# A change to a kernel

A Trainium2 kernel in raw Bass. Each change is traced through the code before it is run; then its result is given, and at the end why.

## The inputs

From the reference program:

~~~python
D_MODEL = 1024
BATCH = 1
SEQ = 256
DEPTH = 2
HEAD_DIM = 64
ROPE_THETA = 10000.0
GM_HEADS = D_MODEL // 2 // HEAD_DIM
GM_CHUNK = 128
NSA_HEADS = D_MODEL // 2 // HEAD_DIM
NSA_KV = NSA_HEADS // 4
NSA_HPG = NSA_HEADS // NSA_KV
CMP_LEN = 32
CMP_STRIDE = 16
SEL_BLOCK = 64
SEL_TOPN = 8
WINDOW = 512
Q_BLOCK = 128
POOL_WIDTH = D_MODEL // 2
POOL_WINDOWS = (2, 4, 8, 16)
POOL_GROUP = POOL_WIDTH // len(POOL_WINDOWS)
S5_WIDTH = D_MODEL // 2
S5_GROUP_CH = 16
S5_GROUPS = S5_WIDTH // S5_GROUP_CH
S5_STATE = 64
FFN_DIM = ((8 * D_MODEL // 3 + 255) // 256) * 256
N_EVEN = (DEPTH + 1) // 2
N_ODD = DEPTH // 2
GM_W = GM_HEADS * HEAD_DIM
NSA_W = NSA_HEADS * HEAD_DIM
KV_W = NSA_KV * HEAD_DIM
EVEN_SPLITS = (GM_W, GM_W, NSA_W, KV_W, KV_W, KV_W, KV_W, KV_W, KV_W, 3 * NSA_HEADS)
EVEN_IN = sum(EVEN_SPLITS)
EVEN_OUT = GM_W + NSA_W
ODD_IN = POOL_WIDTH + S5_WIDTH
ODD_OUT = POOL_WIDTH + S5_WIDTH
RMS_EPS = 1e-6
LN_EPS = 1e-5
NEG_INF = -1e30
SEL_FORCE = 1e4
def setup_inputs(seed=0):
    out = dict(first_inputs(seed))
    for name, value in second_inputs(seed + 1).items():
        if name != "x":
            out[name + "_2"] = value
    return out
def setup_inputs(seed=0):
    import zlib
    import numpy as np
    out = dict(_drawn_inputs(seed))
    spreads = {}
    factors = {'hgrn_norm_g_2': 21.609, 'swa_sinks_2': 23.381}
    for name, (base, spread) in spreads.items():
        noise = np.random.default_rng([zlib.crc32(name.encode()), seed]).standard_normal(out[name].shape)
        drawn = base * np.exp(spread * noise) if base else spread * noise
        out[name] = __import__('jax').numpy.asarray(drawn.astype(out[name].dtype))
    for name, factor in factors.items():
        out[name] = (out[name] * factor).astype(out[name].dtype)
    return out
~~~

## The kernel

This version passes the check below. Parts that the changes do not touch are left out, as marked.

~~~python
from contextlib import ExitStack, nullcontext
import numpy as np
import concourse.bass as bass
from concourse import mybir
F32 = mybir.dt.float32
ALU = mybir.AluOpType
ACT = mybir.ActivationFunctionType
AX = mybir.AxisListType
P = 128
T = 256
D = 1024
TT = T // P
KD = D // P
# ... lines 14 to 32 left out
        self.sem, self.base = sem, START
# ... lines 34 to 37 left out
        self.sem, self.n = sem, START
# ... lines 39 to 53 left out
def signals(c, *names):
    for n in names:
        if n not in c.sig:
            c.sig[n] = Signal(c.stack.enter_context(c.nc.semaphore(n)))
    return [c.sig[n] for n in names]
def ffn_stage(c, w_gate, w_up, w_down, per_expert, experts=1, mix=None, keep=1.0, add=0.5, ahead=()):
    nc, x, hT, ps = c.nc, c.x, c.hT, c.ps
# ... lines 61 to 87 left out
    with nc.Block() as block:
# ... lines 89 to 105 left out
        def _(act):
            def gate(s, pair, e, step):
                for h in range(2):
                    act.wait_ge(gate_made.sem, step * 2 + (gb + h + 1))
                    act.wait_ge(hidden_made.sem, step * 2 + (hb + h - 3))
                    nc.scalar.activation(silu[2 * s + h], ps[:, 2 * h, 0:T], ACT.Silu).then_inc(silu_made.sem, 1)
# ... lines 112 to 197 left out
        self.sem, self.base = signal.sem, signal.base
        signal.advance(n)
def counted(c, **counts):
# ... lines 201 to 206 stand in the diff
    def sync(self, sp):
        pass
# ... lines 209 to 216 left out
class Rms(Norm):
    def __init__(self, c, gain, order):
        self.c, self.gain, self.order, self.settled = c, gain, order, []
        self.summed, self.biased, self.rooted, self.normed, self.packed, self.high, self.low = counted(
            c, stat_ready=len(order), stat_biased=2, root_ready=2, normed=4, packed=2, input_high=8, input_low=8)
        small = c.small
        self.part = lambda t, q: small[:, 10 + 2 * t + q:11 + 2 * t + q]
# ... lines 224 to 244 left out
        xq, at = self.c.x[:, t, 512 * q:512 * q + 512], 2 * D + 512 * (2 * t + q)
# ... lines 246 to 248 left out
    def vector(self, dve):
# ... lines 250 to 259 left out
        for k in range(KD):
            dve.wait_ge(self.high.sem, self.high.base + k + 1)
# ... lines 262 to 264 left out
    def scalar_start(self, act):
# ... lines 266 to 270 left out
        for t, q in self.order:
            self.wait_x(act, t, q)
            at = 2 * D + 512 * (2 * t + q)
            nc.scalar.activation(c.work[:, at:at + 512], c.x[:, t, 512 * q:512 * q + 512], ACT.Square,
                                 accum_out=self.part(t, q)).then_inc(self.summed.sem, 1)
# ... lines 276 to 280 left out
    def scalar(self, act):
        c, nc = self.c, self.c.nc
        for k in range(KD):
# ... lines 284 to 286 left out
            nc.scalar.activation(by_rows(c.act_high[:, k, :]), self.bank(k), ACT.Copy, scale=self.gain[:, k:k + 1])\
                .then_inc(self.high.sem, 1)
class LayerNorm(Norm):
# ... lines 290 to 295 left out
    def sync(self, sp):
        for n, row in enumerate(self.rows):
            sp.dma_start(self.c.rowbuf[:, n, :], row.partition_broadcast(P)).then_inc(self.loaded.sem, 16)
# ... lines 299 to 318 left out
    def scale(self, dve):
        c, nc, small = self.c, self.c.nc, self.c.small
        for t in range(TT):
            dve.wait_ge(self.rooted.sem, self.rooted.base + self.squares + t + 1)
            c.vchain(dve, nc.vector.reciprocal(small[:, 6 + t:7 + t], small[:, 2 + t:3 + t]))
            for h in range(2):
                at = slice(512 * h, 512 * h + 512)
                nc.vector.tensor_scalar(c.x[:, t, at], self.normed_rows(t)[:, at], self.moments(t)[:, 0:1],
                                        small[:, 6 + t:7 + t], ALU.subtract, ALU.mult).then_inc(self.normed.sem, 1)
    def vector(self, dve):
# ... lines 329 to 332 left out
        def high(k):
            dve.wait_ge(self.made.sem, self.made.base + k + 1)
            nc.vector.tensor_copy(c.act_high[:, k, :], c.cat[:, k, :]).then_inc(self.high.sem, 1)
        def low(k):
            dve.wait_ge(self.high.sem, self.high.base + k + 1)
# ... lines 338 to 370 left out
class FinalLayerNorm(LayerNorm):
# ... lines 372 to 375 left out
        self.part = lambda t, q: c.small[:, 10 + 2 * t + q:11 + 2 * t + q]
# ... lines 377 to 381 left out
        at = slice(512 * q, 512 * q + 512)
# ... lines 383 to 394 left out
    def scale(self, dve):
        c, nc, small = self.c, self.c.nc, self.c.small
        for t in range(TT):
            dve.wait_ge(self.rooted.sem, self.rooted.base + 3 * t + 3)
            c.vchain(dve, nc.vector.reciprocal(small[:, 6 + t:7 + t], small[:, 2 + t:3 + t]))
            for h in range(2):
                at = slice(512 * h, 512 * h + 512)
                nc.vector.tensor_scalar(c.x[:, t, at], self.normed_rows(t)[:, at], self.moments(t)[:, 0:1],
                                        small[:, 6 + t:7 + t], ALU.subtract, ALU.mult).then_inc(self.normed.sem, 1)
    def tensor(self, pe):
        norm_turns(self.c, self, pe, lambda t: self.c.x[:, t, :])
    def scalar_start(self, act):
        c, nc = self.c, self.c.nc
        for t in range(TT):
            for q in range(2):
                self.wait_x(act, t, q)
                at = D * t + 512 * q
                nc.scalar.activation(c.work[:, at:at + 512], c.x[:, t, 512 * q:512 * q + 512], ACT.Square,
                                     accum_out=self.part(t, q)).then_inc(self.rooted.sem, 1)
            act.wait_ge(self.summed.sem, self.summed.base + t + 1)
# ... lines 415 to 421 stand in the diff
            for k in range(4 * h, 4 * h + 4):
# ... lines 423 to 428 stand in the diff
    def scalar(self, act):
# ... lines 430 to 436 left out
class Ahead:
# ... lines 438 to 444 left out
        self.high, self.low = signals(c, "weight_high_made", "weight_low_dve")
    def sync(self, sp, low_counts):
        for n in range(2):
            sp.wait_ge(self.low.sem, low_counts[n])
            sp.dma_start(self.c.raw[self.raws[n]][:, 0:self.width], self.sources[n]).then_inc(self.loaded[n].sem, 16)
    def scalar(self, act, n):
        c, w = self.c, slice(0, self.width)
        act.wait_ge(self.loaded[n].sem, self.counts[n])
        c.nc.scalar.activation(c.weight_high[:, self.slots[n], w], c.raw[self.raws[n]][:, w], ACT.Copy).then_inc(self.high.sem, 1)
    def vector(self, dve, high_count):
        c, w = self.c, slice(0, self.width)
        dve.wait_ge(self.high.sem, high_count)
        c.nc.vector.tensor_tensor(c.weight_low[:, self.low_slot, w], c.raw[self.raws[0]][:, w],
                                  c.weight_high[:, self.slots[0], w].bitcast(F32), ALU.subtract).then_inc(self.low.sem, 1)
# ... lines 459 to 463 left out
def split_ffn_stage(c, norm, next_norm, w_gate, w_up, w_down, keep=1.0, add=0.5, then=None, tables=None, aside=None):
    nc, x, ps = c.nc, c.x, c.ps
# ... lines 466 to 474 left out
    high, low, made, silu_made, hidden_made, hidden_high, hidden_low, summed, added = signals(
# ... lines 476 to 486 left out
    gate = [c.work[:, T * (4 + h):T * (5 + h)] for h in range(2)]
    rise = [c.work[:, T * (6 + h):T * (7 + h)] for h in range(2)]
    halves = lambda bank: ps[:, bank, :].rearrange("p (s t) -> p t s", s=2)
    next_norm.x_at = lambda t, q, sem=added.sem, base=added.base: (sem, base + 2 * t + q + 1)
# ... lines 491 to 509 left out
    after = Step(G // 2, 0)
    first, second = [(0, 0, 0, 0), (1, 1, 1, 0)], (2, 0, 2, 0)
    with nullcontext(c.block) as block:
# ... lines 513 to 534 left out
        def _(act):
            def make_high(u, done=None):
                number, _, third, turn = u
                act.wait_ge(loaded[third].sem, turn * 16 + (lb[third] + 16))
                if done is not None:
                    act.wait_ge(made.sem, done)
                nc.scalar.activation(highs[third], raws[third], ACT.Copy).then_inc(high.sem, 1)
            def silus(n):
                for h in range(2):
                    act.wait_ge(gate_made.sem, n * 2 + (gate_made.base + h + 1))
                    act.wait_ge(hidden_made.sem, n * 2 + (db + h - 1))
                    nc.scalar.activation(silu[h], gate[h], ACT.Silu).then_inc(silu_made.sem, 1)
# ... lines 547 to 575 left out
        def _(dve):
            def make_low(u, done=None):
                number, half, third, _ = u
                dve.wait_ge(high.sem, number + (hb + 1))
                if done is not None:
                    dve.wait_ge(made.sem, done)
                nc.vector.tensor_tensor(lows[half], raws[third], highs[third].bitcast(F32), ALU.subtract).then_inc(low.sem, 1)
# ... lines 583 to 624 left out
            if aside is not None:
                pieces = aside.vector(dve)
# ... lines 627 to 656 left out
        def _(pe):
            def split(u):
                number, half, third, _ = u
                pe.wait_ge(low.sem, number + (wb + 1))
                return highs[third], lows[half]
            def across(u, n, bank, fresh=False, last_first=False):
                freed, count = (gate_made, gate_made.base) if bank == 0 else (rise_made, rise_made.base)
                w = [m.rearrange("p (k f) -> p k f", k=KD) for m in split(u)]
                part = lambda k, h, low: w[low][:, k, P * h:P * h + P]
                if fresh:
                    for k in range(KD):
                        pe.wait_ge(norm.low.sem, norm.low.base + k + 1)
                        for h in range(2):
                            if k < KD - 1:
                                both_parts(c, 2 * h + bank, part(k, h, 0), k)
                            high_part(c, 2 * h + bank, part(k, h, 1), k)
                    for h in range(2):
                        both_parts(c, 2 * h + bank, part(KD - 1, h, 0), KD - 1).then_inc(made.sem, 1)
                    return
                for h in range(2):
                    pe.wait_ge(freed.sem, n * 2 + (count + h - 1))
                    both_parts(c, 2 * h + bank, part(0, h, 0), 0)
                    for k in range(KD):
                        high_part(c, 2 * h + bank, part(k, h, 1), k)
                    for k in range(1, KD):
                        last = both_parts(c, 2 * h + bank, part(k, h, 0), k)
                    last.then_inc(made.sem, 3 if h == 1 and last_first else 1)
# ... lines 684 to 744 left out
def even_stage(c, norm, next_norm, units, e, then):
    nc, ps, x, seg = c.nc, c.ps, c.x, c.seg
# ... lines 747 to 751 left out
    made, taken, taken_dve, high, low, added, x_half = signals(
        c, "product_made", "product_taken", "product_taken_dve", "weight_high_made", "weight_low_dve", "x_added", "x_half_final")
    next_norm.x_at = lambda t, q, half=x_half, rows=taken_dve, at=(x_half.base, taken_dve.base): (
        (rows.sem, at[1] + 3 + q) if t else (half.sem, at[0] + q + 1))
# ... lines 756 to 761 left out
    scored, read, biased, exped, factored, weighted, probs, probs_taken, attended, att_high, att_low = signals(
# ... lines 763 to 783 left out
    S = [c.work[:, 1024 * b:1024 * b + 1024].rearrange("p (a k) -> p a k", a=4) for b in range(3)]
# ... lines 785 to 790 left out
    with nullcontext(c.block) as block:
# ... lines 792 to 810 left out
        def _(pe):
            def split(n):
                pe.wait_ge(low.sem, low.base + n + 1)
                return [m[:, 0:width(n)] for m in (highs[n % 3], lows[n % 2])]
            def project(n):
# ... lines 816 to 819 left out
                for i in range(KD):
# ... lines 821 to 823 left out
                    for a in range(2):
                        part = slice(P * a, P * a + P)
# ... lines 826 to 972 left out
        def _(act):
            def make_high(n):
                w = slice(0, width(n))
                act.wait_ge(loaded[n % 3].sem, loaded[n % 3].base + 16 * (n // 3 + 1))
                if n >= 3:
                    act.wait_ge(made.sem, made.base + n - 2)
                nc.scalar.activation(highs[n % 3][:, w], raws[n % 3][:, w], ACT.Copy).then_inc(high.sem, 1)
# ... lines 980 to 1056 left out
        def _(dve):
            link = lambda ins: c.vchain(dve, ins)
            def make_low(n):
                w = slice(0, width(n))
                dve.wait_ge(high.sem, high.base + n + 1)
                if n >= 2:
                    dve.wait_ge(made.sem, made.base + n - 1)
                nc.vector.tensor_tensor(lows[n % 2][:, w], raws[n % 3][:, w], highs[n % 3][:, w].bitcast(F32), ALU.subtract)\
                    .then_inc(low.sem, 1)
# ... lines 1066 to 1294 left out
        for part in ln2:
# ... lines 1296 to 1306 left out
        for part in parts:
# ... lines 1308 to 1320 left out
        for _ in range(7):
# ... lines 1322 to 1401 left out
GATE, VALUE, ODD_UNITS = 6, 7, 10
INSERTED = {0: 1, 3: 2, 6: 3, 11: 4, 13: 5}
POOLED, MIXED = 8, 9
def odd_stage(c, norm, next_norm, units, operators, weights, scale, b_in, decay, phases, readout, skip, then):
    nc, ps, x = c.nc, c.ps, c.x
# ... lines 1407 to 1411 left out
    made, taken, taken_dve, high, low, x_half = signals(
        c, "product_made", "product_taken", "product_taken_dve", "weight_high_made", "weight_low_dve", "x_half_final")
    next_norm.x_at = lambda t, q, half=x_half, rows=taken_dve, at=(x_half.base, taken_dve.base): (
        (rows.sem, at[1] + 3 + q) if t else (half.sem, at[0] + q + 1))
    driven, rotated, scanned, unrotated, read, y_made, y_high, y_low = signals(
# ... lines 1417 to 1432 left out
    gate = c.work[:, 0:1024].rearrange("p (m t) -> p m t", m=4)
# ... lines 1434 to 1436 left out
    quarter = lambda bank, m: ps[:, bank + m // 2, T * (m % 2):T * (m % 2) + T]
    read_of = lambda m: quarter(4, m)
    pair = lambda m, n: m[:, 2 * n:2 * n + 2, :]
    with nullcontext(c.block) as block:
# ... lines 1441 to 1447 left out
        def _(pe):
            def split(n):
                pe.wait_ge(low.sem, low.base + n + 1)
                return highs[n % 3], lows[n % 2]
            def project(n):
# ... lines 1453 to 1455 left out
                for k in range(KD):
# ... lines 1457 to 1459 left out
                    for a in range(2):
                        part = slice(P * a, P * a + P)
# ... lines 1462 to 1481 left out
            def out(n, bank):
                first = 0 if n < GATE else 4
# ... lines 1484 to 1558 left out
        def _(act):
            def make_high(n):
                act.wait_ge(loaded[n % 3].sem, loaded[n % 3].base + 16 * (n // 3 + 1))
                if n >= 3:
                    act.wait_ge(made.sem, made.base + n - 2)
                nc.scalar.activation(highs[n % 3], raws[n % 3], ACT.Copy).then_inc(high.sem, 1)
# ... lines 1565 to 1601 left out
            nc.scalar.activation(gate, ps[:, 2:4, :].rearrange("p b (a t) -> p (b a) t", a=2), ACT.Sigmoid)\
                .then_inc(taken.sem, 1)
# ... lines 1604 to 1611 left out
        def _(dve):
            link = lambda ins: c.vchain(dve, ins)
            def make_low(n):
                dve.wait_ge(high.sem, high.base + n + 1)
                if n >= 2:
                    dve.wait_ge(made.sem, made.base + n - 1)
                nc.vector.tensor_tensor(lows[n % 2], raws[n % 3], highs[n % 3].bitcast(F32), ALU.subtract).then_inc(low.sem, 1)
# ... lines 1619 to 1651 left out
            def y_split(i):
                dve.wait_ge(y_high.sem, y_high.base + i + 1)
                nc.vector.tensor_tensor(pair(c.hidden_low, i), pair(y, i), pair(c.hidden_high, i).bitcast(F32),
                                        ALU.subtract).then_inc(y_low.sem, 1)
# ... lines 1656 to 1660 left out
            def glu_product(i):
                dve.wait_ge(taken.sem, taken.base + 5)
                dve.wait_ge(made.sem, made.base + VALUE + 1)
                nc.vector.tensor_tensor(pair(g, i), one(6 + i), pair(gate, i), ALU.mult).then_inc(glu_made.sem, 1)
            def glu_split(i):
                dve.wait_ge(glu_high.sem, glu_high.base + i + 1)
                nc.vector.tensor_tensor(c.act_low[:, 4 + 2 * i:6 + 2 * i, :], pair(g, i),
                                        c.act_high[:, 4 + 2 * i:6 + 2 * i, :].bitcast(F32), ALU.subtract).then_inc(glu_low.sem, 1)
# ... lines 1669 to 1752 left out
    for first, end, at in ((RQ, HF, 0), (HF, HQ, 16), (HQ, HI, 12), (HI, RG, 20), (RG, GA, 8), (HGATE, SQ, 24),
                           (SQ, GB, 28), (GC, SO, 42)):
# ... lines 1755 to 1760 left out
    for first, gate, out in ((GA, 34, 0), (GB, 38, 4)):
# ... lines 1762 to 1765 left out
    for branch, first in enumerate((GA, GB)):
# ... lines 1767 to 1769 left out
def mixer_stage(c, norm, next_norm, layer, decay, rotation, cos, sin, causal, reset, mask, sinks, raw_bounds, bound, rest, norm_gain, then):
    nc, ps, d, seg = c.nc, c.ps, c.dram, c.seg
# ... lines 1772 to 1776 left out
    made, taken, taken_dve, high, low, added = signals(
# ... lines 1778 to 1790 left out
    sw_scored, read, biased, sw_exped, factored, weighted, probs, probs_taken, attended, output = signals(
# ... lines 1792 to 1804 left out
    gate, held, ours, sw_out = c.gates, (c.held_high, c.held_low), (c.act_high, c.act_low), seg[:, 0:8]
# ... lines 1806 to 1813 left out
    next_norm.x_at = lambda t, q, half=x_half, rows=taken_dve, at=(x_half.base, taken_dve.base + UNITS - scalar_count(UNITS - 1)): (
        (half.sem, at[0] + 1) if t == 0 and q == 3 else (rows.sem, at[1] - 3 + q))
    def wait_taken(eng, u):
        if by_scalar(u):
            eng.wait_ge(taken.sem, taken.base + scalar_count(u))
# ... lines 1819 to 1837 left out
    S = [c.work[:, 1024 * b:1024 * b + 1024].rearrange("p (a k) -> p a k", a=4) for b in range(3)]
# ... lines 1839 to 1843 left out
    PASSES = 8
    scale = HD ** -0.5
    with nullcontext(c.block) as block:
        @block.sync
        def _(sp):
            norm.sync(sp)
            for u in range(2, UNITS):
                sp.wait_ge(low.sem, low.base + u - 1)
                sp.dma_start(raws[u % 2], weight_unit(d, layer, u)).then_inc(loaded[u % 2].sem, 16)
                if u == SK + 3:
                    wait_taken(sp, SK)
                    sp.dma_start(seg[0:HD, 30:32, :], seg[HD:P, 28:30, :]).then_inc(swapped.sem, 16)
# ... lines 1856 to 1864 stand in the diff
            def product(u):
# ... lines 1866 to 1871 left out
                for k in range(KD):
# ... lines 1873 to 1879 left out
                    for a in range(2):
                        part = slice(P * a, P * a + P)
# ... lines 1882 to 1986 left out
            def sw_attend(n):
# ... lines 1988 to 1997 left out
                last.then_inc(attended.sem, 1)
# ... lines 1999 to 2031 left out
        def _(act):
            def make_high(u):
                act.wait_ge(loaded[u % 2].sem, loaded[u % 2].base + 16 * (u // 2 + 1))
                if u >= 3:
                    act.wait_ge(made.sem, made.base + u - 2)
                nc.scalar.activation(weight_high[u % 3], raws[u % 2], ACT.Copy).then_inc(high.sem, 1)
            def unload(u):
                act.wait_ge(made.sem, made.base + u + 1)
                take = lambda dst, func=ACT.Copy: nc.scalar.activation(dst, region(u), func).then_inc(taken.sem, 1)
                half_tanh = lambda dst: nc.scalar.activation(dst, region(u), ACT.Tanh, scale=0.5).then_inc(taken.sem, 1)
# ... lines 2042 to 2245 left out
        def _(dve):
            link = lambda ins: c.vchain(dve, ins)
            def make_low(u):
                dve.wait_ge(high.sem, high.base + u + 1)
                if u >= 2:
                    dve.wait_ge(made.sem, made.base + u - 1)
                nc.vector.tensor_tensor(weight_low[u % 2], raws[u % 2], weight_high[u % 3].bitcast(F32),
                                        ALU.subtract).then_inc(low.sem, 1)
# ... lines 2254 to 2302 left out
            def ret_split(i):
                dve.wait_ge(cat_high.sem, cat_high.base + i + 1)
                nc.vector.tensor_tensor(held[1][:, 2 * i:2 * i + 2, :], o_ret[:, 2 * i:2 * i + 2, :],
                                        held[0][:, 2 * i:2 * i + 2, :].bitcast(F32), ALU.subtract).then_inc(cat_low.sem, 1)
# ... lines 2307 to 2361 left out
            def hg_split(i):
                dve.wait_ge(cat_high.sem, cat_high.base + 4 + i + 1)
                nc.vector.tensor_tensor(held[1][:, 2 * i:2 * i + 2, :], O[i // 2][:, 2 * (i % 2):2 * (i % 2) + 2, :],
                                        held[0][:, 2 * i:2 * i + 2, :].bitcast(F32), ALU.subtract).then_inc(cat_low.sem, 1)
            def sw_bias(n):
# ... lines 2367 to 2379 left out
                nc.vector.tensor_tensor(st(n, 2), sink, st(n, 0), ALU.subtract).then_inc(biased.sem, 1)
# ... lines 2381 to 2384 left out
            def sw_split(i):
                dve.wait_ge(cat_high.sem, cat_high.base + 8 + i + 1)
                nc.vector.tensor_tensor(held[1][:, 2 * i:2 * i + 2, :], sw_out[:, 2 * i:2 * i + 2, :],
                                        held[0][:, 2 * i:2 * i + 2, :].bitcast(F32), ALU.subtract).then_inc(cat_low.sem, 1)
            def merged_split(i):
                dve.wait_ge(merged_high.sem, merged_high.base + i + 1)
                nc.vector.scalar_tensor_tensor(out=ours[1][:, 2 * i:2 * i + 2, :], in0=c.merged[:, 2 * i:2 * i + 2, :],
                                               scalar=0.5, in1=ours[0][:, 2 * i:2 * i + 2, :].bitcast(F32), op0=ALU.mult,
                                               op1=ALU.subtract).then_inc(merged_low.sem, 1)
# ... lines 2394 to 2449 left out
        def _(pool):
# ... lines 2451 to 2462 left out
            for i in range(4):
# ... lines 2464 to 2466 left out
                nc.gpsimd.tensor_tensor(o, o, gate[i % 2], ALU.mult).then_inc(gated.sem, 1)
# ... lines 2468 to 2493 left out
    for s in (added, hg_scored, hg_turned, masked, driven, drive_taken, stated, hg_made, hg_kept,
              hg_square, sums_taken, hg_scaled, sw_scored, read, biased, sw_exped, factored, weighted, probs, probs_taken,
              attended, output):
# ... lines 2497 to 2502 left out
    if first_layer:
# ... lines 2504 to 2510 stand in the diff
        self.above, self.equal = square(128), square(256)
        self.column = lambda n: w[:, 400 + 2 * n:402 + 2 * n]
# ... lines 2513 to 2526 stand in the diff
            for n, row in enumerate(last_rows):
                sp.dma_start(c.rowbuf[:, n, :], row.partition_broadcast(P)).then_inc(more_gains.sem, 16)
        @block.vector
        def _(dve):
# ... lines 2531 to 2541 left out
            dve.wait_ge(logits_made.sem, logits_made.base + 1)
# ... lines 2543 to 2546 left out
            link(V.tensor_tensor(choice.equal, other, own, ALU.is_equal))
            link(V.tensor_tensor(choice.equal, choice.equal, lower.unsqueeze(1).to_broadcast([P, TT, E, E]), ALU.mult))
            link(V.tensor_tensor(choice.above, choice.above, choice.equal, ALU.add))
            link(V.tensor_reduce(choice.rank, choice.above, axis=AX.X, op=ALU.add))
            V.tensor_scalar(one, choice.rank, 0.0, None, ALU.is_equal)
            link(V.tensor_scalar(two, choice.rank, 1.0, None, ALU.is_equal))
            V.tensor_tensor(r.chosen, one, two, ALU.add).then_inc(chosen_made.sem, 1)
            link(V.tensor_tensor(choice.tmp, one, two, ALU.subtract))
# ... lines 2555 to 2561 stand in the diff
            dve.wait_ge(placed.sem, placed.base + 2)
            link(V.tensor_copy(r.place, ps[:, 2, 0:2 * E].rearrange("p (t e) -> p t e", t=TT)))
        @block.scalar
        def _(act):
            norm.scalar_start(act)
            norm.take(act, c.hT)
            for h in range(2):
# ... lines 2569 to 2575 stand in the diff
        def _(pe):
            norm.tensor(pe)
            for k in range(KD):
                pe.wait_ge(unloaded.sem, unloaded.base + k + 1)
                for t in range(TT):
# ... lines 2581 to 2586 stand in the diff
            last.then_inc(placed.sem, 1)
            nc.tensor.matmul(ps[:, 2, 0:E], earlier, r.chosen[:, 0], start=True, stop=True)
            nc.tensor.matmul(ps[:, 2, E:2 * E], earlier, r.chosen[:, 1], start=True, stop=False)
            nc.tensor.matmul(ps[:, 2, E:2 * E], c.ones, r.chosen[:, 0], start=False, stop=True).then_inc(placed.sem, 1)
# ... lines 2591 to 2601 stand in the diff
    link(V.tensor_scalar(s(3), s(2), 1.0, None, ALU.add))
    link(V.reciprocal(s(4), s(3)))
    link(V.tensor_tensor(s(5), s(2), s(4), ALU.mult))
    for t in range(TT):
        link(V.tensor_scalar(choice.tmp[:, t], choice.two[:, t], s(5)[:, t:t + 1], None, ALU.mult))
        link(V.scalar_tensor_tensor(out=r.weight[:, t], in0=choice.one[:, t], scalar=s(4)[:, t:t + 1], in1=choice.tmp[:, t],
                                    op0=ALU.mult, op1=ALU.add))
def weights_stage(c, r, choice):
# ... lines 2610 to 2615 left out
    nc, ps = c.nc, c.ps
# ... lines 2617 to 2639 left out
class MoeUnits:
# ... lines 2641 to 2648 left out
        self.high, self.low, self.used = signals(c, "moe_unit_high", "moe_unit_low_dve", "moe_parts_used")
        flat = lambda m: m.rearrange("p s n -> p (s n)")
        self.parts = flat(c.weight_high[:, 0:2]), flat(c.weight_low)
    def gate(self, n, j):
        return (6 * n - 2 if n else 0) + j
# ... lines 2654 to 2658 left out
        at = HALF * ((2 * u + h) % 4)
# ... lines 2660 to 2664 left out
    def make_high(self, act, u):
        raw = self.c.slots[u % 6]
        act.wait_ge(self.loaded[u % 6].sem, self.loaded[u % 6].base + 16 * (u // 6 + 1))
        for h in range(2):
            if u >= 2:
# ... lines 2670 to 2678 stand in the diff
                .then_inc(self.low.sem, 1)
def experts_stage(c, r, iota, units, keep, choice):
    nc, ps, x, E = c.nc, c.ps, c.x, EXPERTS
    STEPS = units.steps
# ... lines 2683 to 2692 stand in the diff
    parts_of = lambda e: [m[:, :, SLOTS * (e % 2):SLOTS * (e % 2) + SLOTS] for m in pairs[e // 2 % 2]]
    columns = lambda bank: ps[:, bank, :].rearrange("p (k s) -> p k s", k=4)
    pair_columns = lambda bank: ps[:, bank, :].rearrange("p (k s) -> p k s", k=2)
# ... lines 2696 to 2703 stand in the diff
        def _(sp):
            for u in range(MOE_UNITS_AHEAD, len(units.sources)):
# ... lines 2706 to 2708 left out
        def _(pe):
            mm = nc.tensor.matmul
            def gather(p, piece, bank):
# ... lines 2712 to 2718 stand in the diff
                        last = mm(pair_columns(bank)[:, k, :], c.x_parts[part][:, t, at:at + P],
                                  c.picks[:, t, 2 * (p % 2):2 * (p % 2) + 2, :].rearrange("p e s -> p (e s)"),
                                  start=(k == 0 and t == 0), stop=(k == 1 and t == TT - 1), skip_group_check=True)
                last.then_inc(gathered.sem, 1)
# ... lines 2723 to 2730 left out
            def side(n):
# ... lines 2732 to 2739 left out
                else:
                    gather(e // 2 + 1, 4 * (e % 2) + m - 1, 0)
            def side_taken(n):
                e, m = n // PER, n % PER
                if m == 0:
                    pe.wait_ge(given_taken.sem, given_taken.base + e + 1)
# ... lines 2746 to 2756 stand in the diff
                        k = first + 2 * h + i
                        last = three_passes(nc, ps[:, bank, :], [m[:, k, :] for m in parts_of(e)], [m[:, i, :] for m in w],
                                            k == 0, k == KD - 1)
                    last.then_inc(used.sem, 1)
            def gate(n):
                if n:
# ... lines 2763 to 2771 stand in the diff
                for j in range(2):
                    across(units.up(n, j), 4 * j, n // PER, 1)
            def turn(n):
                pe.wait_ge(hidden_made.sem, hidden_made.base + n + 1)
                for i in range(4):
                    last = nc.tensor.transpose(ps[:, 1, P * i:P * i + P], hidden[:, P * i:P * i + P], c.ident)
                last.then_inc(turned.sem, 1)
            def down(n):
                e, m = n // PER, n % PER
                pe.wait_ge(hidden_low.sem, hidden_low.base + n + 1)
                if m == 0 and e:
                    pe.wait_ge(y_low.sem, y_low.base + 2 * e)
# ... lines 2784 to 2793 left out
            def combine(e):
                pe.wait_ge(given_taken.sem, given_taken.base + e + 1)
                for q in range(2):
                    pe.wait_ge(y_low.sem, y_low.base + 2 * e + q + 1)
                    for t in range(TT):
                        for n, y in enumerate((c.y_high, c.y_low)):
                            last = mm(ps[:, 4 + 2 * t + q, :], c.given[:, e % 2, P * t:P * t + P],
                                      y[:, 512 * q:512 * q + 512], start=(e == 0 and n == 0), stop=(e == E - 1 and n == 1),
# ... lines 2802 to 2810 stand in the diff
                turn(n)
                if n + 1 < STEPS:
                    gate(n + 1)
                    if n % PER == 0 and n:
                        combine(n // PER - 1)
# ... lines 2816 to 2819 left out
        @block.scalar
# ... lines 2821 to 2827 stand in the diff
                act.wait_ge(given.sem, given.base + e + 1)
# ... lines 2829 to 2838 left out
            def take_outputs(e):
                act.wait_ge(used.sem, used.base + 2 * units.down(PER * e + PER - 1, 1) + 2)
# ... lines 2841 to 2849 stand in the diff
            for n in range(STEPS):
                e, m = n // PER, n % PER
                if n + 1 < STEPS:
                    units.make_high(act, units.gate(n + 1, 0))
                    if m == 0 and e:
                        take_outputs(e - 1)
                    units.make_high(act, units.gate(n + 1, 1))
# ... lines 2857 to 2874 left out
        def _(dve):
            def pick(e):
                for t in range(TT):
                    last = nc.vector.tensor_scalar(c.picks[:, t, e % 4, :], iota, r.place[:, t, e:e + 1], r.chosen[:, t, e:e + 1],
# ... lines 2879 to 2885 stand in the diff
                dve.wait_ge(silu_made.sem, silu_made.base + n + 1)
# ... lines 2887 to 2894 left out
            def split_outputs(e):
                for q in range(2):
                    dve.wait_ge(y_high.sem, y_high.base + 2 * e + q + 1)
                    at = slice(512 * q, 512 * q + 512)
                    nc.vector.scalar_tensor_tensor(out=c.y_low[:, at], in0=ps[:, 2 + q, :], scalar=weight_of(e),
                                                   in1=c.y_high[:, at].bitcast(F32), op0=ALU.mult, op1=ALU.subtract)\
# ... lines 2901 to 2917 stand in the diff
                if n + 1 < STEPS:
                    units.make_low(dve, units.gate(n + 1, 0))
                    if m == 0 and e:
                        split_outputs(e - 1)
                    units.make_low(dve, units.gate(n + 1, 1))
                    make_hidden_low(n)
                    units.make_low(dve, units.up(n + 1, 0))
# ... lines 2925 to 2938 left out
            for q in range(2):
                for t in range(TT):
                    dve.wait_ge(combined.sem, combined.base + 2 * q + t + 1)
# ... lines 2942 to 2948 left out
def moe_stage(c, norm, last_rows, router, lower, earlier, iota):
# ... lines 2950 to 2956 left out
    units = MoeUnits(c, *weights, EXPERTS * G // 2)
    choice = Choice(c)
# ... lines 2959 to 2969 left out
def second_layer(c, layer, norms):
# ... lines 2971 to 2985 left out
    else:
        moe_stage(c, norms[1], (d["ln_ffn_g"][1], d["ln_ffn_b"][1]), router, lower, t[:, 3760:3888], t[:, 3888:4016])
def make_norms(c):
# ... lines 2989 to 2991 left out
    norms = [Rms(c, c.gains[:, KD * n:KD * n + KD], by_half if n in (2, 5) else by_row[0:2] if n == 0 else by_row) for n in range(6)]
    norms.append(FinalLayerNorm(c, (d["ln_in_g"], d["ln_in_b"]), columns(0), c.vtm[:, 0, :]))
# ... lines 2994 to 2999 stand in the diff
    loads = [(c.x, c.dram["x"].rearrange("o (t p) d -> p (o t) d", p=P)), (c.ident, c.dram["c_ident"]),
             (c.gains, c.dram["l_gains"])]
    loaded, = signals(c, "first_loaded")
    homes = c.raw_order[0:2]
    weights = signals(c, *("weights_loaded%d" % r for r in homes))
# ... lines 3005 to 3077 left out
SIGNALS = ("stat_ready stat_biased x_half_final root_ready normed packed unloaded gains_loaded "
# ... lines 3079 to 3087 left out
           "logits_made logit_diff_made logit_exp_made mix_spread chosen_made placed moe_picked moe_gathered "
           "moe_taken moe_loaded0 moe_loaded1 moe_loaded2 moe_loaded3 moe_loaded4 moe_loaded5 moe_unit_high "
           "moe_unit_low_dve moe_parts_used moe_silu_made moe_hidden_made moe_hidden_turned moe_hidden_high "
           "moe_hidden_low moe_combined input_high input_low weight_high_made weight_low_dve s_silu_made s_gate_summed s_up_summed "
           "s_hidden_made s_hidden_high s_hidden_low s_summed product_taken_dve merged_added hg_gated cat_high "
# ... lines 3093 to 3099 stand in the diff
        c.bytes = c.bytes + int(np.prod(shape)) * 4
        return c.stack.enter_context(nc.sbuf_tensor(name, [P, *shape], F32))[...]
# ... lines 3102 to 3104 left out
    c.x = sb("x", TT, D)
    c.ring = sb("ring", 2, KD * GW)
    c.work = sb("work", 4096)
# ... lines 3108 to 3110 left out
    c.ident = sb("ident", P)
# ... lines 3112 to 3121 left out
    part = lambda n, *shape: c.stack.enter_context(nc.sbuf_tensor(n, [P, *shape], mybir.dt.float32r))[...]
    c.act = part("act_parts", KD, 2, T)
    c.act_high, c.act_low = c.act[:, :, 0, :], c.act[:, :, 1, :]
    c.weight_high, c.weight_low = part("weight_high", 3, KD * GW), part("weight_low", 2, KD * GW)
    c.ps = c.stack.enter_context(nc.psum_tensor("ps", [P, 8, 512], F32))[...]
def enter_phase(c, phase):
    c.phase.close()
    c.phases += 1
    tensor = lambda name, dtype, *shape: c.phase.enter_context(
        c.nc.sbuf_tensor("%s_%d" % (name, c.phases), [P, *shape], dtype))[...]
# ... lines 3132 to 3144 left out
    c.x_parts = tensor("x_high", F32R, TT, D), tensor("x_low", F32R, TT, D)
# ... lines 3146 to 3148 left out
    c.y_high, c.y_low = tensor("y_high", F32R, D), tensor("y_low", F32R, D)
def program(nc, dram, stages):
    with ExitStack() as stack:
# ... lines 3152 to 3162 left out
        norms = make_norms(c)
# ... lines 3164 to 3330 left out
~~~

## The check

Each version is built for the chip and then run in the instruction-level simulator with its race detector on. The run must end, and the outputs must be finite and agree with the reference within bounds. A version can fail by a data race, a semaphore race, a deadlock, NaN or inf, wrong values, a read of memory that it has not written, or a refusal by the build. The simulator fills memory that was never written with NaN and refuses most reads of bytes that still belong to an earlier tile.

## Change 1, to the kernel above

~~~diff
--- before.py
+++ after.py
@@ -201,6 +201,7 @@
     return [Counted(signals(c, name)[0], n) for name, n in counts.items()]
 class Norm:
     x_at = None
+    fill, fill_behind = 0, 0
     def wait_x(self, eng, t, q):
         if self.x_at is not None:
             eng.wait_ge(*self.x_at(t, q))
@@ -415,7 +416,11 @@
             nc.scalar.activation(c.small[:, 2 + t:3 + t], c.small[:, t:t + 1], ACT.Sqrt).then_inc(self.rooted.sem, 1)
 def by_rows(m):
     return m.rearrange("p (a t) -> p a t", a=TT)
+def run_on(c, bank, count):
+    for _ in range(count):
+        c.nc.tensor.matmul(c.ps[:, bank, :], c.act_high[:, 0, 0:P], c.act[:, 0, :, :].rearrange("p a t -> p (a t)"), start=True, stop=True)
 def norm_turns(c, norm, pe, rows):
+    run_on(c, 3, norm.fill)
     for t in range(TT):
         for h in range(2):
             pe.wait_ge(norm.normed.sem, norm.normed.base + 2 * t + h + 1)
@@ -423,6 +428,7 @@
                 last = c.nc.tensor.transpose(norm.bank(k)[:, t, :], rows(t)[:, P * k:P * k + P], c.ident)
             if t == TT - 1:
                 last.then_inc(norm.packed.sem, 1)
+    run_on(c, 3, norm.fill_behind)
 class Rows:
     def __init__(self, norm):
         self.norm = norm
@@ -1856,9 +1862,6 @@
                     sp.dma_start(seg[HD:P, 30:32, :], seg[0:HD, 28:30, :]).then_inc(swapped.sem, 16)
             if ahead is not None:
                 ahead.sync(sp, [low.base + UNITS - 1, low.base + UNITS])
-            else:
-                sp.wait_ge(attended.sem, attended.base + PASSES)
-                next_norm.sync(sp)
         @block.tensor
         def _(pe):
             norm.tensor(pe)
@@ -2504,7 +2507,7 @@
         bound_made.advance(1)
 class Choice:
     def __init__(self, c):
-        w = c.work[:, 2 * D:3 * D]
+        w = c.work
         pair = lambda o: w[:, o:o + 16].rearrange("p (t e) -> p t e", t=TT)
         square = lambda o: w[:, o:o + 128].rearrange("p (t e f) -> p t e f", t=TT, e=EXPERTS)
         self.logits, self.rank, self.one, self.two, self.tmp = (pair(16 * n) for n in range(5))
@@ -2513,14 +2516,15 @@
 def route_stage(c, norm, last_rows, router, lower, earlier, r, units, choice):
     nc, ps, x, small, E = c.nc, c.ps, c.x, c.small, EXPERTS
     packed, unloaded, gains, scaled, more_gains = norm.packed, norm.made, norm.loaded, norm.scaled, signals(c, "gains_loaded")[0]
-    logits_made, diff_made, exp_made, chosen_made, placed, x_parts, x_lows = signals(
-        c, "logits_made", "logit_diff_made", "logit_exp_made", "chosen_made", "placed", "moe_x_high", "moe_x_low")
+    logits_made, diff_made, exp_made, chosen_made, placed, x_parts = signals(
+        c, "logits_made", "logit_diff_made", "logit_exp_made", "chosen_made", "placed", "moe_x_high")
     logits, one, two = choice.logits, choice.one, choice.two
     s = choice.column
     with nullcontext(c.block) as block:
         @block.sync
         def _(sp):
             norm.wait_x(sp, 1, 3)
+            norm.sync(sp)
             for u in range(MOE_UNITS_AHEAD):
                 units.load(sp, u)
             sp.wait_ge(scaled.sem, scaled.base + 4)
@@ -2555,7 +2559,6 @@
             link(V.tensor_tensor(choice.tmp, choice.tmp, logits, ALU.mult))
             link(V.tensor_reduce(s(0), choice.tmp, axis=AX.X, op=ALU.add))
             V.tensor_scalar(s(1), s(0), -1.0, None, ALU.mult).then_inc(diff_made.sem, 1)
-            split_rows(c, dve, x_parts, x_lows, 0)
             dve.wait_ge(placed.sem, placed.base + 1)
             link(V.tensor_reduce(s(5)[:, 0:1], ps[:, 3, 0:E], axis=AX.X, op=ALU.max))
             link(V.tensor_copy(r.most, s(5)[0:1, 0:1]))
@@ -2569,7 +2572,6 @@
                 act.wait_ge(scaled.sem, scaled.base + 2 * h + 2)
                 xh = slice(512 * h, 512 * h + 512)
                 nc.scalar.activation(c.x_parts[0][:, :, xh], x[:, :, xh], ACT.Copy).then_inc(x_parts.sem, 1)
-            units.make_high(act, 0)
             act.wait_ge(diff_made.sem, diff_made.base + 1)
             nc.scalar.activation(s(2), s(1), ACT.Exp).then_inc(exp_made.sem, 1)
         @block.tensor
@@ -2581,6 +2583,7 @@
                     last = nc.tensor.matmul(ps[:, t, 0:E], c.hT[:, k, P * t:P * t + P], router[:, k, :], start=(k == 0),
                                             stop=(k == KD - 1))
             last.then_inc(logits_made.sem, 1)
+            run_on(c, 3, 12)
             pe.wait_ge(chosen_made.sem, chosen_made.base + 1)
             for t in range(TT):
                 last = nc.tensor.matmul(ps[:, 3, 0:E], c.ones, r.chosen[:, t], start=(t == 0), stop=(t == TT - 1))
@@ -2591,11 +2594,6 @@
     for sig in (logits_made, diff_made, exp_made, chosen_made):
         sig.advance(1)
     placed.advance(2)
-def split_rows(c, dve, high, low, h):
-    dve.wait_ge(high.sem, high.base + h + 1)
-    at = slice(512 * h, 512 * h + 512)
-    c.nc.vector.tensor_tensor(c.x_parts[1][:, :, at], c.x[:, :, at], c.x_parts[0][:, :, at].bitcast(F32), ALU.subtract)\
-        .then_inc(low.sem, 1)
 def weigh_choice(c, dve, r, choice):
     V, s = c.nc.vector, choice.column
     link = lambda ins: c.vchain(dve, ins)
@@ -2670,9 +2668,9 @@
                 act.wait_ge(self.used.sem, self.used.base + 2 * (u - 2) + h + 1)
             self.c.nc.scalar.activation(self.half(u, h)[0], raw[:, HALF * h:HALF * h + HALF], ACT.Copy)\
                 .then_inc(self.high.sem, 1)
-    def make_low(self, dve, u, halves=(0, 1)):
+    def make_low(self, dve, u):
         raw = self.c.slots[u % 6]
-        for h in halves:
+        for h in range(2):
             dve.wait_ge(self.high.sem, self.high.base + 2 * u + h + 1)
             high, low = self.half(u, h)
             self.c.nc.vector.tensor_tensor(low, raw[:, HALF * h:HALF * h + HALF], high.bitcast(F32), ALU.subtract)\
@@ -2683,10 +2681,10 @@
     PER = STEPS // E
     used = units.used
     (picked, gathered, taken, taken_low, given, given_taken, silu_made, hidden_made, turned, hidden_high, hidden_low,
-     y_high, y_low, combined, x_parts, x_lows) = signals(
+     y_high, y_low, combined, x_parts) = signals(
         c, "moe_picked", "moe_gathered", "moe_taken", "moe_taken_low", "moe_given", "moe_given_taken", "moe_silu_made",
         "moe_hidden_made", "moe_hidden_turned", "moe_hidden_high", "moe_hidden_low", "moe_output_high",
-        "moe_output_low", "moe_combined", "moe_x_high", "moe_x_low")
+        "moe_output_low", "moe_combined", "moe_x_high")
     silu, hidden = c.work[:, 0:512], c.work[:, 512:1024]
     PAIRS = E // 2
     pairs = [(c.act_high, c.act_low), (c.more_high, c.more_low)]
@@ -2696,8 +2694,6 @@
     gate_done = lambda n: used.base + 2 * units.gate(n, 1) + 2
     up_done = lambda n: used.base + 2 * units.up(n, 1) + 2
     weight_of = lambda e: c.slot_weight[:, e:e + 1]
-    def gathered_at(p, part, quarter):
-        return gathered.base + 8 * p + (4 * part + quarter if p else 2 * quarter + part) + 1
     with nc.Block() as block:
         @block.sync
         @when(c, "sync")
@@ -2712,7 +2708,7 @@
                 part, quarter = piece // 4, piece % 4
                 pe.wait_ge(picked.sem, picked.base + 2 * p + 2)
                 if part:
-                    pe.wait_ge(x_lows.sem, x_lows.base + quarter // 2 + 1)
+                    pe.wait_ge(x_parts.sem, x_parts.base + 3)
                 for k in range(2):
                     at = 256 * quarter + P * k
                     for t in range(TT):
@@ -2746,11 +2742,8 @@
                 elif m <= 4 and e // 2 + 1 < PAIRS:
                     by = taken_low if e % 2 else taken
                     pe.wait_ge(by.sem, by.base + 4 * (e // 2 + 1) + m)
-            def across(u, first, e, bank, pieces=None):
+            def across(u, first, e, bank):
                 for h in range(2):
-                    if pieces is not None:
-                        pe.wait_ge(taken.sem, taken.base + pieces + first // 2 + h + 1)
-                        pe.wait_ge(taken_low.sem, taken_low.base + pieces + first // 2 + h + 1)
                     pe.wait_ge(units.low.sem, units.low.base + 2 * u + h + 1)
                     w = [m.rearrange("p (k f) -> p k f", k=2) for m in units.half(u, h)]
                     for i in range(2):
@@ -2763,9 +2756,11 @@
                     pe.wait_ge(silu_made.sem, silu_made.base + n)
                 if n >= 2:
                     side_taken(n - 2)
-                pieces = 4 * (n // (2 * PER)) if n % (2 * PER) == 0 else None
+                if n % (2 * PER) == 0:
+                    pe.wait_ge(taken.sem, taken.base + 4 * (n // (2 * PER)) + 4)
+                    pe.wait_ge(taken_low.sem, taken_low.base + 4 * (n // (2 * PER)) + 4)
                 for j in range(2):
-                    across(units.gate(n, j), 4 * j, n // PER, 0, pieces)
+                    across(units.gate(n, j), 4 * j, n // PER, 0)
             def up(n):
                 if n:
                     pe.wait_ge(hidden_low.sem, hidden_low.base + n)
@@ -2802,9 +2797,8 @@
                                       skip_group_check=True)
                         if e == E - 1:
                             last.then_inc(combined.sem, 1)
-            for quarter in range(4):
-                gather(0, quarter, quarter)
-                gather(0, 4 + quarter, 4 + quarter)
+            for piece in range(8):
+                gather(0, piece, piece)
             gate(0)
             up(0)
             for n in range(STEPS):
@@ -2821,7 +2815,7 @@
         @when(c, "scalar")
         def _(act):
             def take_gathered(p, quarter, bank):
-                act.wait_ge(gathered.sem, gathered_at(p, 0, quarter))
+                act.wait_ge(gathered.sem, gathered.base + 8 * p + quarter + 1)
                 nc.scalar.activation(pairs[p % 2][0][:, 2 * quarter:2 * quarter + 2, :], pair_columns(bank), ACT.Copy)\
                     .then_inc(taken.sem, 1)
             def take_given(e):
@@ -2841,9 +2835,10 @@
                 for q in range(2):
                     nc.scalar.activation(c.y_high[:, 512 * q:512 * q + 512], ps[:, 2 + q, :], ACT.Copy, scale=weight_of(e))\
                         .then_inc(y_high.sem, 1)
-            units.make_high(act, 1)
+            units.make_high(act, 0)
             for quarter in range(4):
                 take_gathered(0, quarter, quarter)
+            units.make_high(act, 1)
             units.make_high(act, units.up(0, 0))
             units.make_high(act, units.up(0, 1))
             make_silu(0)
@@ -2879,7 +2874,7 @@
                                                    ALU.is_equal, ALU.mult)
                 last.then_inc(picked.sem, 1)
             def take_gathered(p, quarter, bank):
-                dve.wait_ge(gathered.sem, gathered_at(p, 1, quarter))
+                dve.wait_ge(gathered.sem, gathered.base + 8 * p + quarter + 5)
                 nc.vector.tensor_copy(pairs[p % 2][1][:, 2 * quarter:2 * quarter + 2, :], pair_columns(bank))\
                     .then_inc(taken_low.sem, 1)
             def make_hidden(n):
@@ -2901,17 +2896,15 @@
                         .then_inc(y_low.sem, 1)
             pick(0)
             pick(1)
-            split_rows(c, dve, x_parts, x_lows, 1)
-            take_gathered(0, 0, 4)
-            take_gathered(0, 1, 5)
-            units.make_low(dve, 0, (0,))
-            take_gathered(0, 2, 6)
-            units.make_low(dve, 0, (1,))
-            take_gathered(0, 3, 7)
+            dve.wait_ge(x_parts.sem, x_parts.base + 2)
+            nc.vector.tensor_tensor(c.x_parts[1], c.x, c.x_parts[0].bitcast(F32), ALU.subtract).then_inc(x_parts.sem, 1)
+            weigh_choice(c, dve, r, choice)
+            units.make_low(dve, 0)
+            for quarter in range(4):
+                take_gathered(0, quarter, 4 + quarter)
             units.make_low(dve, 1)
             units.make_low(dve, units.up(0, 0))
             units.make_low(dve, units.up(0, 1))
-            weigh_choice(c, dve, r, choice)
             make_hidden(0)
             for n in range(STEPS):
                 e, m = n // PER, n % PER
@@ -2994,6 +2987,8 @@
     norms.append(LayerNorm(c, (d["ln_mix_g"][0], d["ln_mix_b"][0]), columns(1), 4))
     norms.append(LayerNorm(c, (d["ln_ffn_g"][0], d["ln_ffn_b"][0]), columns(2)))
     norms.append(LayerNorm(c, (d["ln_mix_g"][1], d["ln_mix_b"][1]), columns(3), 4))
+    for norm, fill in zip(norms[1:], (6, 8, 6, 6, 8, 31, 9, 14, 9)):
+        norm.fill, norm.fill_behind = fill, 3
     return norms
 def start_stage(c, first):
     nc = c.nc
@@ -3093,7 +3088,7 @@
            "cat_low merged_high merged_low weights_loaded2 unit_made x_added rows_scaled cmp_filled cmp_shifted "
            "cmp_kept cmp_ready k_swapped gm_masked gm_made gm_high gm_low s5_high s5_low "
            "pool_high pool_low glu_made glu_high glu_low moe_x_high moe_taken_low moe_given moe_given_taken "
-           "moe_output_high moe_output_low moe_x_low ").split()
+           "moe_output_high moe_output_low ").split()
 def allocate(c):
     nc = c.nc
     def sb(name, *shape):
~~~

### Trace

1. Hunks in order.
- `Norm` gains `fill, fill_behind = 0, 0`.
- New `run_on` issues `count` matmuls into PSUM bank 3. The stationary is `c.act_high[:, 0, 0:P]` and the moving operand is `c.act[:, 0, :, :]`. `norm_turns` calls it before and after the transposes.
- The mixer's sync block loses `attended` wait plus `next_norm.sync`; `route_stage` gains `norm.sync(sp)`.
- `Choice` moves from work columns 2048.. to 0...
- `moe_x_low` and `split_rows` go; `moe_x_high` now counts to 3.
- `units.make_high(act, 0)` moves from route to experts.
- Route's PE queue gets `run_on(c, 3, 12)`.
- `make_low` loses `halves`; `across` loses `pieces`; the gather order becomes 0..7, with matching counts on ACT and DVE.
- `weigh_choice` moves before `make_low(dve, 0)`.
- `make_norms` gives norms 1 to 9 fills of 6, 8, 6, 6, 8, 31, 9, 14, 9 and `fill_behind` 3.
- `SIGNALS` loses one name.

2. Operands of `run_on`. `c.act` is `[P, KD, 2, T]`, so the moving operand is 2 × 256 = 512 columns and the output is 512 fp32, exactly one 2 KiB bank. The stationary is 128 columns. Both are float32r. Shapes and memories are legal. `start=True, stop=True` overwrites, so nothing accumulates.

3. Are the bytes of `act` written before the first fill? The zip starts at `norms[1:]`, so norm 0 keeps zero. Norm 0's own high and low writes would precede norm 1 if norm 0 runs first; `start_stage` and the stage list are left out. No printed line shows an unwritten read.

4. Route stage gather counts. PE runs pieces 0..7 and each increments `gathered` by 1. ACT for quarter 0 waits base+1 and for quarter 3 base+4. DVE for quarter 0 waits base+5 and for quarter 3 base+8. Part is `piece // 4`, so pieces 4..7 are the low part in banks 4..7. For a later p, `gathered.base + 8 * p + quarter + 5` matches the same numbering. These agree.

5. `moe_x_high`. ACT in route increments it to 1 and 2. DVE in experts waits for 2, subtracts, and increments to 3; PE waits for 3 before piece 4. Each value has one ordered path. Pieces 0..3 wait only for `picked`; the high rows come from the earlier route block, and the `with nc.Block()` of experts follows it. That part is as before and the change does not alter it.

6. Can experts' start deadlock? ACT does `make_high(0)`, which for u < 2 waits only for the load. DVE picks, subtracts, runs `weigh_choice`, then `make_low(0)` waits high 1 and 2, which ACT supplies first. DVE `take_gathered` waits 5..8, which PE supplies once `x_parts` is 3. ACT takes quarters, then makes unit 1 high. `gate(0)` waits `taken` 4 and `taken_low` 4, then the lows of units 0 and 1. Unit 2's high waits `used`, which gate(0) supplies. There is no cycle.

7. `Choice` now overlaps `silu = c.work[:, 0:512]`. `column(n)` starts at 400 and the squares span 128..384, all within 512. Is `weigh_choice` done before `make_silu(0)` writes? ACT's silu follows PE's gate(0), which needs `taken_low` 4. DVE issues those copies after `weigh_choice`, whose operations are each passed to `link`, so the final reads have been waited on. The move before `make_low(0)` therefore closes the new overlap. Against the norm's use of work, the logits are written only after `logits_made`, which follows all eight `unloaded` counts; normalised rows are read by DVE earlier. The exact home of `normed_rows` is left out.

8. `norm.sync` in route. It comes after `norm.wait_x(sp, 1, 3)`, so x is final and the mixer has consumed its `rowbuf` neighbours. Afterwards SP waits `scaled` 4, reached from DVE after statistics; nothing the row loads need is behind SP. No deadlock appears, and `attended` is implied by final x.

9. Route's twelve matmuls into bank 3. They follow the logits, whose loop waited `unloaded` for k = 0..7, so the transposed banks have been taken. They precede `ps[:, 3, 0:E]` on PE, and DVE reads bank 3 only after `placed` 1. `act_high` is next written in experts by ACT after `gathered`. This call is ordered, apart from what may still write `act` in route, where the norm takes into `c.hT`.

10. `fill_behind`: three matmuls after the transposes. In `norm_turns`, for t = 1, h = 0, `last.then_inc(norm.packed.sem, 1)` makes `packed` 1; h = 1 makes it 2. The three matmuls come after both increments and carry no increment. They read all of `c.act[:, 0]`, high and low.

11. Who writes those bytes next? For Rms, `nc.scalar.activation(by_rows(c.act_high[:, k, :]), self.bank(k), ACT.Copy, ...)` with k = 0 writes exactly `act_high[:, 0]`. Its source is the transposed bank, so its wait should be on `packed`; lines 284 to 286 are left out. An increment of a transpose cannot cover a matmul issued later. For the write to be ordered after the fills it would have to wait for something PE signals later. The next PE signal is `made` in `across` or `project`, but that waits `norm.low` k = 0, which itself depends on this write. So no later PE increment could be waited for without a deadlock. The pair is unordered: PE reads `act_high[:, 0]` while ACT may write it. With `packed` 1 fired before the h = 1 transposes, ACT may well write first or in the middle.

12. Does LayerNorm escape? `high(k)` on DVE waits `made` and writes `c.act_high[:, k, :]`; `made` comes from unloads of the transposed banks. The same argument applies, again with no PE signal after the fills. The low writes to `act_low[:, 0]` are equally open.

13. The leading fills write bank 3 before any `normed` wait, so a previous stage's ACT or DVE read of bank 3 could overlap. In the odd stage `gate` reads `ps[:, 2:4]`, but earlier than its last products; the last banks are left out. Possible, not established. The values in bank 3 are discarded, so results would stay finite and right unless bank 3 still holds live data.

14. Weighing. The MoE reshuffle closes on its counts. The first open access is the `fill_behind` read of `act[:, 0]` against the norm's own write of `act_high[:, 0]`, first at the first norm with a nonzero fill. It is independent of schedule as an ordering gap. The Trainium skill's overview page says separate engines are ordered only by semaphores. The forecast is a data race, with unseen waits the remaining doubt.

Verdict before the run: it fails with a data race (chance of passing: 23 in 100).

### Result

The version failed with a data race.

~~~text
RaceCondition: Single-core race (core 0)
WRITE(act_parts) without proper synchronization with prior op READ(act_parts) which is PE instruction #1009, but this WRITE is only synchronized with PE instructions through #1006.
Prior Instruction I-1458 :  PE Matmult out=[dt.float32@ps_set+1536:[[4096, 128], [1, 512]]] in=[dt.float32r@act_parts_set:[[4096, 128], [1, 512]], dt.float32r@act_parts_set:[[4096, 128], [1, 128]]] start_tensor_calc=True stop_tensor_calc=True tile_size=(128, 128) tile_position=(0, 0) 
Current Instruction I-2394 : ACT Activation wait:S[packed]>=12 out=[dt.float32r@act_parts_set:[[4096, 128], [1, 256]]] in=[dt.float32@ps_set+2048:[[4096, 128], [512, 2], [1, 128]], 0, dt.float32@gains_fm_set+8:[[48, 128], [1, 1]], 0] func=ActivationFunctionType.Copy  update:S[input_high]++1
~~~

## Trying a fix

Steps 10 and 11 found it: #1006 is the last wait-covered PE instruction and #1009 the third `fill_behind` matmul; ACT waits `packed` 12, which no trailing fill raises. `run_on` needs operands nobody rewrites: `c.ident`, already used by the transposes, so the fills still run behind `packed`.

~~~diff
--- before.py
+++ after.py
@@ -419,5 +419,5 @@
 def run_on(c, bank, count):
     for _ in range(count):
-        c.nc.tensor.matmul(c.ps[:, bank, :], c.act_high[:, 0, 0:P], c.act[:, 0, :, :].rearrange("p a t -> p (a t)"), start=True, stop=True)
+        c.nc.tensor.matmul(c.ps[:, bank, 0:P], c.ident, c.ident, start=True, stop=True)
 def norm_turns(c, norm, pe, rows):
     run_on(c, 3, norm.fill)
~~~

All fills then read only the identity, which earlier transposes already read, so neither the high nor the low write of `act` meets a trailing fill. Each fill writes 128 fp32 columns of bank 3 and keeps its place and count. The remaining risk is bank 3 itself: at a later norm a leading fill may overwrite it while left-out code of the preceding stage still reads it. The reported norm's leading fills drew no complaint. Chance of passing: 66 in 100.

The patched version failed with a data race.

~~~text
PsumBankConflict: PSUM bank conflict (core 0): PE WRITE(ps) and the earlier DVE READ(ps) both use PSUM bank 3, partitions 0-31, and nothing orders them: the earlier instruction is DVE instruction #278 and engine PE is only synchronized with DVE instructions through #274. Two engines may not access one 2048-byte PSUM bank within the same 32-partition quadrant at the same time, reads included and whether or not their bytes overlap (here partitions 0-127 on DVE and 0-127 on PE): the bank is one single-ported RAM per partition and the hardware does not arbitrate. On trn2 the NEFF runs to completion and NRT reports TRAINIUM_NC_ERROR_TYPE_PSUM_COLLISION (NRT_EXEC_COMPLETED_WITH_ERR, code 1004), a colliding read can return corrupted data and a colliding Activation or DVE write is mostly dropped; measured for every pairing of a PE write, an Activation read or write and a DVE read or write in one block, clean across quadrants and across banks. Order the two with a semaphore wait, or put them on different banks. (neuron-cc's scheduler fences such pairs, in a pass concourse does not run; Tile s
~~~

### A second try, on top of the first

The first try cured the `act_parts` race; a fault it hid now shows. A PE write into bank 3 is synchronised with DVE only through #274, while DVE #278 reads that bank; the message is cut at its end. Step 13 held this possible: `run_on(c, 3, norm.fill)` stands before every `normed` wait, so PE may still be behind the previous stage's sums into `x`, likely the read named. A repair must supply the end of those reads. `x_at` names it: the final waits are q = 1 for both row tiles after the FFN, even and odd stages, and q = 3 after the mixer, as `norm.wait_x(sp, 1, 3)` shows. Both tiles are awaited because their semaphores can differ. Waiting for `normed` instead would take the leading fills out of the time of the statistics.

~~~diff
--- before.py
+++ after.py
@@ -202,5 +202,5 @@
 class Norm:
     x_at = None
-    fill, fill_behind = 0, 0
+    fill, fill_behind, last = 0, 0, 1
     def wait_x(self, eng, t, q):
         if self.x_at is not None:
@@ -421,4 +421,7 @@
         c.nc.tensor.matmul(c.ps[:, bank, 0:P], c.ident, c.ident, start=True, stop=True)
 def norm_turns(c, norm, pe, rows):
+    if norm.fill:
+        for t in range(TT):
+            norm.wait_x(pe, t, norm.last)
     run_on(c, 3, norm.fill)
     for t in range(TT):
@@ -1818,4 +1821,5 @@
     def scalar_count(u):
         return sum(by_scalar(n) for n in range(u + 1))
+    next_norm.last = 3
     next_norm.x_at = lambda t, q, half=x_half, rows=taken_dve, at=(x_half.base, taken_dve.base + UNITS - scalar_count(UNITS - 1)): (
         (half.sem, at[0] + 1) if t == 0 and q == 3 else (rows.sem, at[1] - 3 + q))
~~~

The leading fills now follow the final `x` signals, so DVE reads that feed `x` precede them, and the later `normed` waits need the same sums, so no new cycle is expected. The risk is a wrong last q at a stage whose lines are left out, which would leave a read open or deadlock, and a bank 3 access that does not feed `x`. A trailing fill meeting such a read would still fail. Chance of passing: 68 in 100.

The patched version passed the check.

The patched version, not run on a chip, is cured: its fills read only `c.ident`, and leading ones wait for final `x`. The run does not show that DVE #278 feeds `x`, or test each value of `last` alone; both rested in part on left-out lines. "A repair must supply the end of those reads" is too strong: a bank with no open use would also do. So is the first try's "`run_on` needs operands nobody rewrites": moving the last `packed` increment to the last trailing fill would also order the reported write. Given up: 512-column fills and leading fills before `x` is final; leading and route operands changed though only trailing ones were flagged.

## Why change 1 failed

Two rules decide the case. Engines are ordered only by semaphores, and an increment on a matmul or transpose covers that instruction and PE's earlier ones, not matmuls issued later; the first message and the Trainium skill's page on PSUM bear this out. Before the change, `norm_turns` issued nothing behind the last transposes, so the last `packed` count covered every PE instruction up to its end.

The second rule is about PSUM: two engines need an order wherever they use one bank in one 32-partition quadrant, whether or not the bytes overlap and whether or not the product is kept. The message and the same page state it. Before the change, the norm's first PE instructions were transposes behind `normed` waits. The leading fills came ahead of those waits and so had only PE's earlier waits, which by the second message reached DVE #274 and not the read #278. Waiting for the final `x` signals restores an order that the later waits had given; that the open read was one of the sums into `x` is likely, since the patched version passes.

On the first fault, the overtaken read feeds only a filler product, and being read does not disturb the activation's write.

On a chip. Only the checker objects to this; by the code and the pages no harm to the result on a chip follows (not run).

The trace in hindsight. The forecast of a data race was right, and by the true cause. Steps 10 and 11 decided it.

One inference in step 11 does not fit. `packed` 1 does fire before the h = 1 transposes, but it does not follow that this count releases the flagged write. The reported write was synchronized through #1006, three PE instructions before the reported fill #1009, so likely behind every transpose; only the fills were open.

The result settles the doubt over left-out lines 284 to 286: the wait is on `packed`. The message does not name step 12's LayerNorm case.

Step 13 called a leading fill against an earlier read of bank 3 possible, not established. The second run showed an unordered read of that bank by DVE, and the patched version passes with a wait before the leading fills, which bears the step out. Discarded values are not the whole question there: the check objects to the shared bank itself. Steps 3 and 8 also leaned on left-out code.

To carry over. When filler matmuls are added around a block's semaphore waits and increments, check every operand that they read against the writes that any increment ahead of them releases, and the bank that they write against every access by another engine to the same quadrants that no semaphore orders against them, even if their product is discarded.
